# A change to a kernel

A Trainium2 kernel in raw Bass. Each change is traced through the code before it is run; then its result is given, and at the end why.

## The inputs

From the reference program:

~~~python
D_MODEL = 2048
BATCH = 1
SEQ = 256
DEPTH = 1
DEC_BATCH = 8
DEC_SEQ = 1
PAST_LEN = 256
PAGE_SIZE = 128
D_MIX = D_MODEL
D_ATTN = D_MIX // 2
D_SSM = D_MIX - D_ATTN
N_HEADS = 16
HEAD_DIM = D_ATTN // N_HEADS
N_KV = 4
GQ = N_HEADS // N_KV
D_KV = N_KV * HEAD_DIM
CMP_BLOCK = 32
CMP_STRIDE = 16
SEL_BLOCK = 64
N_SEL = 8
WINDOW = 512
Q_BLOCK = 128
FORCE = 1e4
SSM_GROUP = 16
N_SSM_GROUPS = D_SSM // SSM_GROUP
SSM_STATE = 64
MEM_LEN = 256
X_HEADS = 4
X_HEAD_DIM = D_MODEL // X_HEADS
PEER_KEYS = 128
N_EXPERTS = PEER_KEYS * PEER_KEYS
PEER_HEADS = 8
PEER_QDIM = 256
PEER_TOPK = 16
PEER_BLOCK = 128
D_IN = D_ATTN + 6 * D_KV + 3 * N_HEADS + D_SSM
EPS = 1e-6
NEG = -1e30
TINY = 1e-30
kernel_name = "hybrid_nsa_s5_peer_step"
F32 = jnp.float32
~~~

The reference program's inputs, by name, type and shape:

~~~text
x_prompt: float32 [1, 256, 2048]
x_sample: float32 [8, 1, 2048]
mem_prompt: float32 [1, 256, 2048]
cache_k_cmp: float32 [1, 20, 128, 4, 64]
cache_v_cmp: float32 [1, 20, 128, 4, 64]
cache_k_sel: float32 [1, 20, 128, 4, 64]
cache_v_sel: float32 [1, 20, 128, 4, 64]
cache_k_win: float32 [1, 8, 256, 4, 64]
cache_v_win: float32 [1, 8, 256, 4, 64]
state_s5_re: float32 [1, 8, 64, 64]
state_s5_im: float32 [1, 8, 64, 64]
cache_mem_k: float32 [1, 8, 256, 4, 512]
cache_mem_v: float32 [1, 8, 256, 4, 512]
page_table: int32 [8, 2]
g_mix: float32 [1, 2048]
w_in: float32 [1, 2048, 3632]
w_cmp_k: float32 [1, 4, 32]
w_cmp_v: float32 [1, 4, 32]
lam_re: float32 [1, 64, 64]
lam_im: float32 [1, 64, 64]
log_dt: float32 [1, 64]
b_re: float32 [1, 64, 64, 16]
b_im: float32 [1, 64, 64, 16]
c_re: float32 [1, 64, 16, 64]
c_im: float32 [1, 64, 16, 64]
d_skip: float32 [1, 1024]
w_glu: float32 [1, 1024, 1024]
g_attn_out: float32 [1, 1024]
g_ssm_out: float32 [1, 1024]
w_out: float32 [1, 2048, 2048]
g_x: float32 [1, 2048]
g_mem: float32 [1, 2048]
w_xq: float32 [1, 2048, 2048]
w_xk: float32 [1, 2048, 2048]
w_xv: float32 [1, 2048, 2048]
w_xo: float32 [1, 2048, 2048]
g_ffn: float32 [1, 2048]
w_pq: float32 [1, 2048, 2048]
peer_k1: float32 [1, 128, 128]
peer_k2: float32 [1, 128, 128]
peer_u: float32 [1, 16384, 2048]
peer_v: float32 [1, 16384, 2048]
g_final: float32 [2048]
~~~

## The kernel

This version passes the check below. Parts that the changes do not touch are left out, as marked.

~~~python
from contextlib import ExitStack
import numpy as np
import concourse.bass as bass
from concourse import mybir
ALU = mybir.AluOpType
ACT = mybir.ActivationFunctionType
AXX = mybir.AxisListType.X
F32 = mybir.dt.float32
I32 = mybir.dt.int32
U32 = mybir.dt.uint32
P = 128
D = 2048
KT = D // P
TP, TS = 256, 8
NT = TP + TS
# ... lines 16 to 25 left out
ST = GROUPS * SN // P
PH, PK, TOPK = 8, 128, 16
SLOTS = PH * TOPK
# ... lines 29 to 31 left out
Q0, K_CMP, V_CMP, K_SEL, V_SEL, K_WIN, V_WIN, U0, NZ = 0, 8, 10, 12, 14, 16, 18, 20, 28
# ... lines 33 to 75 left out
INS = {
# ... lines 77 to 79 left out
    "s5_par": (P, 3, ST), "s5_b": (P, 2, ST * 32), "s5_c": (P, 2, ST * 32), "s5_h0": (P, 2, ST * TS),
# ... lines 81 to 97 left out
    def wait(self, n=None):
        self.eng.wait_ge(self.sem, self.loop + (self.n if n is None else n))
def build(nc, A):
    with ExitStack() as ctx:
# ... lines 102 to 104 left out
        def S(name):
            if name not in sems:
                sems[name] = ctx.enter_context(nc.semaphore("s_" + name))
            return sems[name]
        bank = [ctx.enter_context(nc.psum_tensor(f"bank{i}", [P, 512], F32)) for i in range(8)]
# ... lines 110 to 114 left out
        y_t = sb("y_t", KT * NT)
        z_t = sb("z_t", NZ * NT)
        gate = sb("gate", NT)
        ring = sb("ring", 4 * D)
# ... lines 119 to 125 left out
        s5p = sb("s5p", 2 * ST)
# ... lines 127 to 136 left out
        X = x_t[:, 0:KT * NT].rearrange("p (t n) -> p t n", n=NT)
        M = m_t[:, :].rearrange("p (t n) -> p t n", n=TP)
        Y = y_t[:, :].rearrange("p (t n) -> p t n", n=NT)
        Z = z_t[:, :].rearrange("p (t n) -> p t n", n=NT)
        R = ring[:, :].rearrange("p (s t n) -> p s t n", s=4, n=P)
        MK = mk_t[:, :].rearrange("p (t n) -> p t n", n=TP)
        MV = mv_n[:, :].rearrange("p (b n) -> p b n", b=QB)
        segs = [("z", NZ), ("gate", 1), ("xk", 16), ("xv", 16), ("dk", 8), ("glu", 4), ("dv", 4), ("out", 16),
# ... lines 145 to 150 left out
        for seg, n in segs:
# ... lines 152 to 154 left out
            for j in range(n):
# ... lines 156 to 159 left out
                last = j | 1 if seg == "xv" else (j + 1) * per.get(seg, 1) - 1
                users.append(("tile", tiles + last + 1) if gemm else (seg + "_used", j + 1))
                at += 1
            tiles += n * per.get(seg, 1) if gemm else 0
            if seg == "gate":
# ... lines 165 to 177 left out
        def sp_stream(sp):
# ... lines 179 to 181 left out
            def stream(seg, src, cols=D):
                n = dict(segs)[seg]
                s0 = start[seg]
                def load(j, k):
                    sp.dma_start(ring[:, k * D:k * D + cols], src(j)).then_inc(S(f"full{k}"), 16)
# ... lines 187 to 191 left out
                if n > 4:
                    with sp.Fori(1, n // 4) as i:
                        for k in range(4):
                            last = k | 1 if seg == "xv" else k
                            if seg in ("mk", "mv"):
                                sp.wait_ge(S(seg + "_used"), i * 4 + (k - 3))
                            else:
                                sp.wait_ge(S("tile"), i * 4 + (tiles_before[seg] + last - 3))
# ... lines 200 to 203 left out
            stream("gate", lambda j: A["w_gate"], KT * 48)
# ... lines 205 to 220 left out
        def pe_norm(pe, tag, sq, t, bk=7):
            n = sq.shape[2]
            for k in range(t):
                if k % (t // 4) == 0:
                    pe.wait_ge(S(tag + "_sq"), k // (t // 4) + 1)
                last = pe.matmul(bank[bk][:, 0:n], lhsT=cc("ones"), rhs=sq[:, k, :], start=(k == 0), stop=(k == t - 1))
            last.then_inc(S(tag + "_sum"), 1)
        def dve_norm(dve, tag, dst, src, t, g0, ro=0):
# ... lines 229 to 232 left out
            for k in range(t):
                dve.scalar_tensor_tensor(out=dst[:, k, :], in0=src[:, k, :], scalar=gain[:, g0 + k:g0 + k + 1],
                                         in1=rst[:, ro + NT:ro + NT + n], op0=ALU.mult, op1=ALU.mult).then_inc(S(tag + "_x"), 1)
        SQ = Y
        MSQ, MSUM = y_t[:, 2048:2048 + TP], y_t[:, 2304:2304 + TP]
        def dve_mem_squares(dve):
            do = Counted(dve, S("mem_acc"))
            dve.wait_ge(S("ld_m"), 16)
            do(dve.tensor_tensor(MSUM, M[:, 0, :], M[:, 0, :], ALU.mult))
            for t in range(1, KT):
                if t > 1:
                    do.wait()
                do(dve.tensor_tensor(MSQ, M[:, t, :], M[:, t, :], ALU.mult))
                do.wait()
                do(dve.tensor_tensor(MSUM, MSUM, MSQ, ALU.add))
            assert do.n == 2 * KT - 1
        def pe_gemm(pe, seg, src, kts, ready=None, after={}):
            n, base = dict(segs)[seg], tiles_before[seg]
            peeled = max(after) // 4 * 4 + 4 if after else 4
            if base:
                pe.wait_ge(S("evac"), base)
            for k in range(peeled):
                s = arrived(pe, seg, k)
                if k >= 4:
                    pe.wait_ge(S("evac"), base + k - 3)
                for t in range(kts):
                    if ready and k == 0 and t < ready[2]:
                        pe.wait_ge(S(ready[0]), t + ready[1])
                    mm = pe.matmul(bank[k % 4][:, 0:src.shape[2]], lhsT=R[:, s, t, :], rhs=src[:, t, :],
# ... lines 262 to 265 left out
            with pe.Fori(peeled // 4, n // 4) as i:
                for k in range(4):
                    s, by, v = full[seg, k]
                    pe.wait_ge(S(by), i * 16 + v)
                    pe.wait_ge(S("evac"), i * 4 + (base + k - 3))
                    for t in range(kts):
                        mm = pe.matmul(bank[k][:, 0:src.shape[2]], lhsT=R[:, s, t, :], rhs=src[:, t, :],
                                       start=(t == 0), stop=(t == kts - 1))
                    mm.then_inc(S("tile"), 1)
        def copy_gemm(act, seg, dst, func=ACT.Copy):
            n, base = dict(segs)[seg] * per.get(seg, 1), tiles_before[seg]
            with act.Fori(0, n // 4) as i:
                for k in range(4):
                    act.wait_ge(S("tile"), i * 4 + (base + k + 1))
                    act.activation(dst[:, bass.ds(i * 4 + k, 1), :].rearrange("p a n -> p (a n)"),
                                   bank[k][:, 0:dst.shape[2]], func).then_inc(S("evac"), 1)
        SQX = z_t[:, 0:KT * NT]
        RMIX = rst[:, NT:2 * NT]
        def dve_z_tile(dve, n):
            dve.wait_ge(S("tile"), n + 1)
            dve.tensor_tensor(Z[:, n, :], bank[n % 4][:, 0:NT], RMIX, ALU.mult).then_inc(S("evac"), 1)
        def dve_z_rest(dve, first):
            with dve.Fori(first // 4, NZ // 4) as i:
                for k in range(4):
                    dve.wait_ge(S("tile"), i * 4 + (k + 1))
                    dve.tensor_tensor(Z[:, bass.ds(i * 4 + k, 1), :].rearrange("p a n -> p (a n)"),
                                      bank[k][:, 0:NT], RMIX, ALU.mult).then_inc(S("evac"), 1)
# ... lines 293 to 305 left out
        def add_gemm(dve, seg, tag):
            n, base = dict(segs)[seg], tiles_before[seg]
            dve.memset(SUM, 0.0).then_inc(S(tag + "_acc"), 1)
            with dve.Fori(0, n // 4) as i:
                for k in range(4):
                    at_ = H[:, bass.ds(i * 4 + k, 1), :].rearrange("p a n -> p (a n)")
                    dve.wait_ge(S("tile"), i * 4 + (base + k + 1))
                    dve.tensor_tensor(at_, at_, bank[k][:, 0:NT], ALU.add).then_inc(S("evac"), 1)
# ... lines 314 to 316 left out
        def act_squares(act, seg, tag):
            n, base = dict(segs)[seg], tiles_before[seg]
            with act.Fori(0, n // 4) as i:
                for k in range(4):
                    act.wait_ge(S("evac"), i * 4 + (base + k + 1))
# ... lines 322 to 327 left out
                .then_inc(S(tag + "_rms"), 1)
        def pe_sum(pe, tag, squares, count):
            pe.wait_ge(S(tag + "_acc"), count)
            pe.matmul(bank[7][:, 0:squares.shape[1]], lhsT=cc("ones"), rhs=squares, start=True, stop=True)\
                .then_inc(S(tag + "_sum"), 1)
        def W(i):
            return x_t[:, i * 256:(i + 1) * 256]
# ... lines 335 to 341 stand in the diff
        BBAR = mk_t[:, D:2 * D].rearrange("p (c j n) -> p c j n", c=2, n=32)
        BT = b_st[:, :].rearrange("p (c t n) -> p c t n", c=2, n=P)
        CT = c_st[:, :].rearrange("p (c j n) -> p c j n", c=2, n=32)
        H0 = s5s[:, 0:2 * ST * TS].rearrange("p (c j b) -> p c j b", c=2, b=TS)
        BU = s5s[:, 2 * ST * TS:4 * ST * TS].rearrange("p (c j b) -> p c j b", c=2, b=TS)
        HS = s5s[:, 4 * ST * TS:6 * ST * TS].rearrange("p (c j b) -> p c j b", c=2, b=TS)
        TMP = s5s[:, 6 * ST * TS:8 * ST * TS].rearrange("p (c j b) -> p c j b", c=2, b=TS)
        def dve_s5_parameters(dve):
# ... lines 350 to 358 left out
            do(dve.tensor_scalar(pr(4), pr(4), MAGIC, None, ALU.subtract))
            do.wait()
            do(dve.scalar_tensor_tensor(out=pr(5), in0=pr(2), scalar=1 / (2 * np.pi), in1=pr(4),
                                        op0=ALU.mult, op1=ALU.subtract))
# ... lines 363 to 368 left out
            do(dve.tensor_scalar(pr(11), pr(9), 1.0, None, ALU.subtract))
# ... lines 370 to 378 left out
            do(dve.tensor_tensor(pr(18), pr(18), pr(19), ALU.subtract))
# ... lines 380 to 386 left out
            t1 = y_t[:, 0:1024].rearrange("p (j n) -> p j n", n=32)
            t2 = y_t[:, 1024:2048].rearrange("p (j n) -> p j n", n=32)
            for part, (f1, f2, op) in enumerate(((fr, fi, ALU.subtract), (fi, fr, ALU.add))):
                if part:
# ... lines 391 to 394 left out
                do(dve.tensor_tensor(BBAR[:, part], t1, t2, op))
# ... lines 396 to 415 left out
        def act_b_transposes(act):
            for n in range(4):
                act.wait_ge(S("b_turned"), n + 1)
                act.activation(b_st[:, n * 512:(n + 1) * 512], bank[4 + n][:, :], ACT.Copy).then_inc(S("b_kept"), 1)
        DV, PO, AC = 13, 9, 3
        BANKS_READ, WR, GR_AT, ROT, HR_AT = 6, 8, 10, 12, 13
        def pool_s5_table(pool, j):
            f = pr(5)[:, j:j + 1]
            base = j * PO
# ... lines 425 to 430 left out
            pool.tensor_scalar(ROUND, ROUND, MAGIC, None, ALU.subtract).then_inc(S("s5_tab"), 1)
            pool.wait_ge(S("s5_tab"), 4 * j + 3)
            pool.tensor_tensor(FRAC, PROD, ROUND, ALU.subtract).then_inc(S("s5_tab"), 1)
        def act_s5_table(act, j):
            act.wait_ge(S("s5_tab"), 4 * j + 4)
            if j >= 2:
                act.wait_ge(S("s5_dve"), DV * (j - 2) + ROT)
                act.wait_ge(S("s5_im"), 5 * (j - 2) + 2)
            if j >= 1:
                act.wait_ge(S("s5_act"), AC * j)
            act.activation(ABS, FRAC, ACT.Abs).then_inc(S("s5_act"), 1)
# ... lines 442 to 460 stand in the diff
            do(dve.tensor_tensor(M1, c, br, ALU.mult))
# ... lines 462 to 469 stand in the diff
            if j >= 1:
                dve.wait_ge(S("s5_im"), 5 * (j - 1) + 2)
            do.wait(7)
            r = pr(3)[:, j:j + 1].to_broadcast([P, TP])
            do(dve.tensor_tensor_scan(GR, r, M1, 0.0, ALU.mult, ALU.add))
            do.wait(8)
            do(dve.tensor_tensor_scan(GI, r, M3, 0.0, ALU.mult, ALU.add))
            do.wait(9)
# ... lines 478 to 516 stand in the diff
        def dve_s5_samples(dve):
            do = Counted(dve, S("s5_smp"))
            ar = pr(9).unsqueeze(2).to_broadcast([P, ST, TS])
            ai = pr(10).unsqueeze(2).to_broadcast([P, ST, TS])
            dve.wait_ge(S("s5_dve"), DV * ST)
            for part, (x, y, op) in enumerate(((ar, ai, ALU.subtract), (ai, ar, ALU.add))):
                if part:
                    do.wait()
# ... lines 525 to 527 left out
                do(dve.tensor_tensor(HS[:, part], TMP[:, 0], TMP[:, 1], op))
                do.wait()
                do(dve.tensor_tensor(HS[:, part], HS[:, part], BU[:, part], ALU.add))
            ds = gain[:, D_SKIP:D_SKIP + 8].unsqueeze(2).to_broadcast([P, 8, TS])
            do(dve.tensor_tensor(Y[:, 8:16, TP:NT], Z[:, U0:NZ, TP:NT], ds, ALU.mult))
# ... lines 533 to 535 left out
                                 bank[6][:, 0:8 * TS].rearrange("p (q b) -> p q b", b=TS), ALU.add))
        def pe_s5_samples(pe):
            pe.wait_ge(S("s5_y"), 8)
            pe.wait_ge(S("s5_smp"), 8)
            for j in range(ST):
                jj, q = j % 4, j // 4
                for part in range(2):
                    mm = pe.matmul(bank[6][32 * jj:32 * jj + 32, q * TS:(q + 1) * TS], lhsT=CT[:, part, j, :],
# ... lines 544 to 570 stand in the diff
                pe_sum(pe, "mix", SQX[:, 0:NT], 5)
            def b_and_mem():
                pe_b_transposes(pe)
                pe.wait_ge(S("b_kept"), 4)
                pe_sum(pe, "mem", MSUM, 2 * KT - 1)
            pe_gemm(pe, "z", X, KT, ready=("xg", 1, KT), after={1: mix_sum, 7: b_and_mem})
# ... lines 577 to 593 stand in the diff
            for q in range(4):
                act.wait_ge(S(f"ld_x{q}"), 16)
                act.activation(SQX[:, 4 * q * NT:4 * (q + 1) * NT], h_t[:, 4 * q * NT:4 * (q + 1) * NT], ACT.Square)\
                    .then_inc(S("mix_sq"), 1)
            act.wait_ge(S("ld_c"), 16)
            act_s5_parameters(act)
            act_root(act, "mix", NT, D)
            act_b_transposes(act)
            act_root(act, "mem", TP, D, ro=2 * NT)
            act.wait_ge(S("gate_raw"), 1)
# ... lines 604 to 611 stand in the diff
        def dve_front(dve):
            dve.wait_ge(S("ld_g"), 16)
            for t in range(KT):
                if t % 4 == 0:
                    dve.wait_ge(S(f"ld_x{t // 4}"), 16)
                dve.tensor_scalar(X[:, t, :], H[:, t, :], gain[:, G_MIX + t:G_MIX + t + 1], None, ALU.mult)\
                    .then_inc(S("xg"), 1)
            assert dve_s5_parameters(dve) == PAR_DONE
            dve.wait_ge(S("mix_rms"), 1)
            dve.reciprocal(RMIX, rst[:, 0:NT]).then_inc(S("mix_r"), 1)
            dve.wait_ge(S("mix_r"), 1)
            for n in range(4):
                dve_z_tile(dve, n)
            dve_mem_squares(dve)
            for n in range(4, 8):
                dve_z_tile(dve, n)
            dve_norm(dve, "mem", M, M, KT, G_MEM, ro=2 * NT)
# ... lines 629 to 635 stand in the diff
                    dve_s5_skip(dve, j // 4 - 1)
            dve_s5_skip(dve, 7)
            dve_s5_samples(dve)
        def pool_front(pool):
            pool.dma_start(par[:, :], A["s5_par"].rearrange("p c j -> p (c j)")).then_inc(S("ld_s5"), 16)
            pool.wait_ge(S("ld_x3"), 16)
            pool.dma_start(mk_t[:, 0:D], A["s5_b"].rearrange("p c n -> p (c n)")).then_inc(S("ld_s5"), 16)
            pool.dma_start(c_st[:, :], A["s5_c"].rearrange("p c n -> p (c n)")).then_inc(S("ld_s5"), 16)
# ... lines 644 to 653 left out
            for n in range(ST + 1):
                if n < ST:
                    pool_s5_table(pool, n)
                if n == 1:
                    pool.dma_start(A["z_kv"].rearrange("t p n -> p t n"), Z[:, K_CMP:U0, :]).then_inc(S("z_stored"), 16)
                if n >= 1:
                    pool_s5(pool, n - 1)
            pool.wait_ge(S("s5_im"), 5 * ST)
            pool.dma_start(A["s5_p"], s5p[:, :]).then_inc(S("stored"), 16)
            pool.wait_ge(S("s5_smp"), 8)
            pool.dma_start(A["s5_s"], s5s[:, 4 * ST * TS:6 * ST * TS]).then_inc(S("stored"), 16)
            pool.wait_ge(S("evac"), tiles_before["glu"])
# ... lines 666 to 676 left out
        def dve_compress(do, src, dst, first=0):
# ... lines 678 to 688 left out
            return do(do.eng.tensor_tensor(dst, hv[:, :, 0, 0:NC], hv[:, :, 1, 1:NC + 1], ALU.add))
# ... lines 690 to 711 left out
        def pe_by_token(pe):
            pe_row_weights(pe)
            for b in range(QB):
                for n, t in enumerate((V_SEL, V_SEL + 1, V_WIN, V_WIN + 1)):
                    tr = pe.transpose(bank[4 + b][:, n * P:(n + 1) * P], Z[:, t, b * P:(b + 1) * P], ident)
                tr.then_inc(S("bt_pe"), 1)
            pe.wait_ge(S("s5_smp"), 10)
            for b in range(QB):
                pe.transpose(bank[6][:, b * 48:(b + 1) * 48], gate[0:48, b * P:(b + 1) * P], ident[0:48, 0:48])
            pe.transpose(bank[6][0:TS, 96:144], gate[0:48, TP:NT], ident[0:48, 0:48]).then_inc(S("bt_pe"), 1)
            pe_mem_tile(pe, ST - 3)
# ... lines 723 to 728 left out
            for n, t in enumerate((K_WIN, K_WIN + 1, V_SEL, V_SEL + 1, V_WIN, V_WIN + 1)):
                tr = pe.transpose(bank[4 + n // 4][0:TS, n % 4 * P:(n % 4 + 1) * P], Z[:, t, TP:NT], ident)
# ... lines 731 to 734 left out
            pe_mem_tile(pe, ST - 2)
# ... lines 736 to 739 left out
            for qb in range(QB):
                for t in range(8):
                    mm = pe.matmul(bank[5 + qb][:, t * 32:(t + 1) * 32], lhsT=Z[:, t, qb * P:(qb + 1) * P],
                                   rhs=CKZ[:, t // 4].rearrange("p e n -> p (e n)"), start=True, stop=True)
                mm.then_inc(S("c_s"), 1)
            pe_mem_tile(pe, ST - 1)
            pe.wait_ge(S("evac"), tiles_before["glu"] - 2)
        def act_by_token(act):
            act.wait_ge(S("s5_cs"), 1)
            for b in range(QB):
                act.wait_ge(S("bt_pe"), b + 1)
                act.activation(VN[:, b, :], bank[4 + b][:, :], ACT.Copy).then_inc(S("bt_act"), 1)
            act.wait_ge(S("bt_pe"), 3)
            act.activation(gn[:, 0:96], bank[6][:, 0:96], ACT.Copy).then_inc(S("bt_act"), 1)
            act.activation(gn[0:TS, 96:144], bank[6][0:TS, 96:144], ACT.Copy).then_inc(S("bt_act"), 1)
            act_mem_tile(act, ST - 4)
            act_mem_tile(act, ST - 3)
            act.wait_ge(S("bt_pe"), 4)
            act.activation(CVN, bank[7][0:NC, 0:256], ACT.Copy).then_inc(S("bt_act"), 1)
            act.wait_ge(S("bt_pe"), 5)
            act.wait_ge(S("s5_im"), 5 * ST)
            act.activation(NEW[:, 0:512], bank[4][0:TS, :], ACT.Copy).then_inc(S("bt_act"), 1)
            act.activation(NEW[:, 512:768], bank[5][0:TS, 0:256], ACT.Copy).then_inc(S("bt_act"), 1)
            act_mem_tile(act, ST - 2)
            act_mem_tile(act, ST - 1)
# ... lines 765 to 767 left out
        def dve_by_token(dve):
# ... lines 769 to 772 left out
            dve_compress(do, lambda kv, hp: Z[:, K_CMP + 2 * kv + hp, 0:TP].rearrange("p (g c j) -> p g c j", g=2, j=STRIDE), CK)
# ... lines 774 to 787 left out
        def dve_compressed(dve):
            dve.wait_ge(S("s5_im"), 5 * ST)
# ... lines 790 to 797 left out
            for qb in range(QB):
# ... lines 799 to 805 left out
                do(dve.tensor_tensor(w, w, cm.unsqueeze(2).to_broadcast([P, HEADS, 16]), ALU.subtract))
# ... lines 807 to 826 left out
        def act_compressed(act):
            for qb in range(QB):
                act.wait_ge(S("c_t"), qb + 1)
                act.activation(CPT[qb], bank[3 + qb][:, 0:256], ACT.Copy).then_inc(S("c_pt"), 1)
# ... lines 831 to 838 left out
        def pe_scores(pe, u):
# ... lines 840 to 843 left out
            q = Z[r, 4 * hp + g, qb * P:(qb + 1) * P]
            pe.matmul(bank[u % 2][:, 0:nk], lhsT=q, rhs=Z[r, K_SEL + hp, 0:nk], start=True, stop=True)
            pe.matmul(bank[u % 2][:, 256:256 + nk], lhsT=q, rhs=Z[r, K_WIN + hp, 0:nk], start=True, stop=True)\
# ... lines 847 to 897 left out
        def act_keep(act, u):
# ... lines 899 to 902 left out
            act.activation(PT[b][:, 0:2 * nk], bank[3 + u % 2][:, 0:2 * nk], ACT.Copy).then_inc(S("att_pt"), 1)
        def pe_values(pe, u):
            qb, hp, g, hh, nk, _ = unit(u)
            b, pair = u % 3, u // 2
# ... lines 907 to 911 left out
            if pair >= 2:
                pe.wait_ge(S("att_o"), pair - 1)
            out = bank[5 + pair % 2][64 * hh:64 * hh + 64, 0:P]
            n = nk // P
            pe.matmul(out, lhsT=CVZ[:, hp, g, hh, :], rhs=CPT[qb][:, hp * P:(hp + 1) * P], start=True, stop=False,
                      tile_position=(0, 64 * hh))
            for r in range(2):
                for k in range(n):
                    mm = pe.matmul(out, lhsT=VN[:, k, r * 256 + kv:r * 256 + kv + HD],
                                   rhs=PT[b][:, (r * n + k) * P:(r * n + k + 1) * P], start=False,
                                   stop=(r == 1 and k == n - 1), tile_position=(0, 64 * hh))
            mm.then_inc(S("att_pv"), 1)
        def act_attended(act, pair):
            qb, hp, g = unit(2 * pair)[:3]
            act.wait_ge(S("att_pv"), 2 * (pair + 1))
            act.activation(Y[:, 4 * hp + g, qb * P:(qb + 1) * P], bank[5 + pair % 2][:, 0:P], ACT.Copy)\
# ... lines 928 to 942 left out
        def dve_sample_queries(dve):
            dve.memset(x_t[:, 3600:4112], 0.0).then_inc(S("qz"), 1)
            dve.wait_ge(S("qz"), 1)
            for hh in range(2):
                r = slice(64 * hh, 64 * hh + 64)
                for c in range(2):
                    for hp in range(2):
                        a = c * 80 + hp * 40 + hh * 4
                        dve.tensor_copy(QZ[r, :, a:a + 4],
                                        Z[r, 4 * hp:4 * hp + 4, TP + c:NT:2].rearrange("p g b -> p b g")).then_inc(S("qz"), 1)
# ... lines 953 to 961 left out
        def pool_caches(pool):
            pool.wait_ge(S("idx"), 3)
            for b in range(TS):
                free(pool, start["dk"] + b)
                s, by, _ = full["dk", b]
                at_ = lambda o, n=256: ring[:, s * D + o:s * D + o + n]
# ... lines 968 to 972 left out
            for b in range(TS):
# ... lines 974 to 976 left out
                at_ = lambda o, n=256: ring[:, s * D + b % 2 * 1024 + o:s * D + b % 2 * 1024 + o + n]
# ... lines 978 to 985 left out
        def dve_sample_compress(dve, b):
# ... lines 987 to 992 left out
            dve_compress(do, lambda kv, hp: ring[:, s * D + 1536:s * D + 2048].rearrange(
                "p (g h c j) -> p g h c j", g=2, h=2, j=STRIDE)[:, :, hp], CKS[:, :, b, :], 2)
        def pe_sample_scores(pe, b):
            if b == 0:
                pe.wait_ge(S("qz"), 9)
                pe.wait_ge(S("evac"), tiles_before["glu"])
# ... lines 999 to 1001 left out
            pages = ring[:, s * D:s * D + 1024].rearrange("p (m h n) -> p m h n", m=4, h=2)
            raw = ring[:, s * D + 1024:s * D + 1536].rearrange("p (m h n) -> p m h n", m=2, h=2)
            pe.wait_ge(S("cmp_s"), COMPRESSED_V * (b + 1))
            for hp in range(2):
                first, last = (b % 2 == 0 and hp == 0), (b % 2 == 1 and hp == 1)
                at_ = dict(tile_position=(0, rows.start), skip_group_check=True)
                pe.matmul(bank[2][rows, :], lhsT=qs(hp, b), rhs=pages[:, :, hp, :], start=first, stop=last, **at_)
                pe.matmul(bank[7][rows, 0:PAST], lhsT=qs(hp, b), rhs=raw[:, :, hp, :], start=first, stop=last, **at_)
                mm = pe.matmul(bank[7][rows, PAST:PAST + 2], lhsT=qs(hp, b), rhs=Z[:, K_SEL + hp:K_WIN + hp + 1:4, TP + b],
                               start=False, stop=last, **at_)
            mm.then_inc(S("dk_used"), 1)
        def pe_sample_turn(pe):
# ... lines 1014 to 1023 left out
            pe.wait_ge(S("evac"), tiles_before["glu"])
            for n in range(8):
                s = arrived(pe, "glu", n // 2)
                if n >= 4:
                    pe.wait_ge(S("evac"), tiles_before["glu"] + n - 3)
                for t in range(8):
                    mm = pe.matmul(bank[n % 4][:, 0:NT], lhsT=R[:, s, n % 2 * 8 + t, :], rhs=Y[:, 8 + t, :],
                                   start=(t == 0), stop=(t == 7))
                mm.then_inc(S("tile"), 1)
            pe.wait_ge(S("evac"), tiles_before["out"])
# ... lines 1034 to 1041 left out
        def act_sample_scores(act):
            act.wait_ge(S("dec_pe"), 1)
            act.wait_ge(S("cmp_s"), COMPRESSED_V * TS)
            for n in range(4):
                act.activation(CVS[:, n * 512:(n + 1) * 512], bank[(0, 1, 5, 6)[n]][0:NC, :], ACT.Copy).then_inc(S("dec_act"), 1)
# ... lines 1047 to 1054 left out
            for c in range(2):
                w = slice(48 * c, 48 * c + 16)
                act.activation(PZ[:, :, :, w], bank[3][:, :].rearrange("p (m b c n) -> p m b c n", m=4, b=4, c=2)[:, :, :, c],
                               ACT.Copy).then_inc(S("dec_act"), 1)
                act.activation(PZC[:, :, w], bank[4][0:NC, 0:P].rearrange("p (b c n) -> p b c n", b=4, c=2)[:, :, c],
                               ACT.Copy).then_inc(S("dec_act"), 1)
            act.activation(PTN, bank[4][0:TS, P:3 * P], ACT.Copy).then_inc(S("dec_act"), 1)
# ... lines 1062 to 1065 left out
            for hh in range(2):
                r = slice(64 * hh, 64 * hh + 64)
                act.activation(Y[r, 0:8, TP:NT].rearrange("p (h g) b -> p h g b", h=2), o[r, :, 4 * hh:4 * hh + 4, :],
                               ACT.Copy).then_inc(S("dec_out"), 1)
        def dve_sample_weights(dve):
# ... lines 1071 to 1107 left out
            assert do.n == 19
            dve.wait_ge(S("evac"), tiles_before["out"])
# ... lines 1110 to 1117 left out
        def pe_sample_values(pe):
# ... lines 1119 to 1122 left out
            for b in range(TS):
                s = arrived(pe, "dv", b // 2)
                rows, c = slice(32 * (b // 2), 32 * (b // 2) + 32), b % 2 * 32
                at_ = dict(start=False, tile_position=(0, rows.start), skip_group_check=True)
                for m in range(4):
                    pe.matmul(bank[5][rows, 0:256], lhsT=PZ[:, m, b // 2, c:c + 32],
                              rhs=ring[:, s * D + b % 2 * 1024 + m * 256:s * D + b % 2 * 1024 + (m + 1) * 256],
# ... lines 1130 to 1143 left out
        def pe_cross(pe):
            pe.wait_ge(S("evac"), tiles_before["xo"])
# ... lines 1146 to 1162 left out
            def sample_keys(j):
# ... lines 1164 to 1167 left out
                for hh in range(2):
                    for d in range(4):
                        t = 4 * hh + d
                        mm = pe.matmul(bank[3][32 * d:32 * d + 32, 0:MEM], lhsT=QX[half][:, t, 32 * b:32 * b + 32],
                                       rhs=ring[:, s * D + t * 256:s * D + (t + 1) * 256],
                                       start=(j == 0 and hh == 0), stop=(j == 15 and hh == 1), tile_position=(0, 32 * d))
# ... lines 1174 to 1197 left out
            for j in range(16):
                b, m = j // 2, j % 2
                s = arrived(pe, "mv", j)
                for h in range(XH):
                    r = b * XH + h
                    mm = pe.matmul(bank[3][32 * h:32 * h + 32, :], lhsT=PX[:, m, 32 * r:32 * r + 32],
                                   rhs=ring[:, s * D + h * XD:s * D + (h + 1) * XD],
                                   start=(j == 0), stop=(j == 15), tile_position=(0, 32 * h))
# ... lines 1206 to 1211 left out
        def dve_sample_xq(dve):
            dve.wait_ge(S("evac"), tiles_before["xo"])
# ... lines 1214 to 1252 left out
        def act_cross(act):
            def keep(u):
# ... lines 1255 to 1258 left out
                act.activation(XT[h % 2][:, :, qb * P:(qb + 1) * P],
                               bank[2][:, 0:256].rearrange("p (m n) -> p m n", m=2), ACT.Copy).then_inc(S("x_pt"), 1)
# ... lines 1261 to 1270 left out
            act.activation(XK, bank[3][:, 0:MEM], ACT.Copy).then_inc(S("xs_k"), 1)
# ... lines 1272 to 1277 left out
            for h in range(XH):
                act.activation(PX[:, :, 32 * h::129], bank[2][:, 0:64].rearrange("p (m b h) -> p h m b", m=2, h=XH)[:, h],
                               ACT.Copy).then_inc(S("xs_act"), 1)
            act.wait_ge(S("mv_used"), 16)
            for n in range(2):
                act.activation(XSO2[n], bank[3][:, n * 256:(n + 1) * 256], ACT.Copy).then_inc(S("xs_act"), 1)
            y = Y[:, :, TP:NT].rearrange("p (h d) b -> p d b h", h=XH)
            for n in range(2):
                act.wait_ge(S("xs_pe"), 2 + n)
                act.activation(y[:, 2 * n:2 * n + 2], bank[n][:, 0:256].rearrange("p (d h b) -> p d b h", d=2, h=XH)[:, :, 0:TS],
                               ACT.Copy).then_inc(S("xs_out"), 1)
        def pe_middle(pe):
# ... lines 1290 to 1304 left out
            pe_norm(pe, "att", X[:, 0:8, :], 8)
# ... lines 1306 to 1308 left out
            pe_gemm(pe, "xq", X, KT, ready=("x_x", 2, KT))
# ... lines 1310 to 1315 left out
        def act_middle(act):
# ... lines 1317 to 1331 left out
            act_norm(act, "att", Y[:, 0:8, :], X[:, 0:8, :], 8, 1024)
# ... lines 1333 to 1338 left out
        def dve_middle(dve):
# ... lines 1340 to 1352 left out
            dve_norm(dve, "x", X, H, KT, G_X)
# ... lines 1354 to 1358 left out
        def pool_middle(pool):
            pool_new_rows(pool)
            pool_caches(pool)
            pool.wait_ge(S("evac"), tiles_before["xq"])
# ... lines 1363 to 1377 left out
        RETRIEVAL = [(0, 2 * q, 2 * q + 2, q * marks(2)[2], h_t[:, 512 + q % 2 * 512:1024 + q % 2 * 512], h_t[:, 1536:2048])
# ... lines 1379 to 1420 left out
        def act_by_rows(act):
            act.wait_ge(S("m_stored"), 32)
            for blk, n in enumerate(BLOCKS):
                for q in range(4):
                    act.wait_ge(S("hn_pe"), 4 * blk + q + 1)
                    act.activation(HN[blk][0:n, q * 512:(q + 1) * 512], bank[4 + q][0:n, :], ACT.Copy).then_inc(S("hn_act"), 1)
# ... lines 1427 to 1442 left out
        def pe_queries(pe):
            base = tiles_before["pq"]
            for n in range(16):
                s = arrived(pe, "pq", n)
                pe.wait_ge(S("evac"), base + max(n - 3, 0))
# ... lines 1448 to 1456 left out
                if n >= 4 and n % 4 == 0:
                    pe.wait_ge(S("evac"), base + n)
                    pe_key_scores(pe, 0, n // 4 - 1, 3 + n // 4)
            pe.wait_ge(S("evac"), base + 16)
            pe_key_scores(pe, 0, 3, 7)
        def act_queries(act):
            base = tiles_before["pq"]
            for n in range(16):
                act.wait_ge(S("tile"), base + n + 1)
                act.activation(XQ[:, n, :], bank[n % 4][:, 0:NT], ACT.Copy).then_inc(S("evac"), 1)
# ... lines 1467 to 1469 left out
            act.activation(QS.rearrange("p (c h t) -> p c h t", c=2, h=PH),
                           XQ[:, :, TP:NT].rearrange("p (h c) t -> p c h t", c=2), ACT.Copy).then_inc(S("qs"), 1)
        def act_scores(act, q):
# ... lines 1473 to 1475 left out
            act.activation(RETRIEVAL[q][4], bank[4 + q][:, :], ACT.Copy).then_inc(S("sco_act"), 1)
# ... lines 1477 to 1491 left out
        def act_keys(act, blk):
            n, lo = BLOCKS[blk], (blk - 1) * D
            for q in range(4):
                act.wait_ge(S("sco_pe"), 4 * blk + q + 1)
                act.activation(x_t[0:n, lo + q * 512:lo + (q + 1) * 512], bank[q][0:n, :], ACT.Copy).then_inc(S("sco_act"), 1)
        def act_samples_keys(act):
            act.wait_ge(S("sco_pe"), 9)
            act.activation(x_t[0:PH * TS, D:D + 256], bank[0][0:PH * TS, 0:256], ACT.Copy).then_inc(S("sco_act"), 1)
        def dve_sixteen(do, n, src, work, groups, width, val, ix):
            r, eng = slice(0, n), do.eng
            def part(t, m, w=width):
# ... lines 1503 to 1517 left out
        def dve_keys(dve, i):
            blk, h0, h1, base, sco, _ = RETRIEVAL[i]
# ... lines 1520 to 1526 left out
        def dve_candidates(dve, i):
            blk, h0, h1, base, sco, cand = RETRIEVAL[i]
# ... lines 1529 to 1544 left out
        def dve_experts(dve, i):
            blk, h0, h1, base = RETRIEVAL[i][:4]
# ... lines 1547 to 1599 left out
        def act_samples_expand(act):
            act.wait_ge(S("ex_pe"), 1)
            for q in range(4):
                act.activation(XN[2][:, q * 512:(q + 1) * 512], bank[4 + q][:, :], ACT.Copy).then_inc(S("ex_act"), 1)
# ... lines 1604 to 1626 left out
        ALL = PAIRS + N_DVE
# ... lines 1628 to 1636 left out
        def pool_gathers(pool, use, v_use):
# ... lines 1638 to 1679 left out
            for part in range(PARTS):
                pool.wait_ge(S("tk"), RETRIEVAL[PARTS + part][3] + marks(2)[2])
# ... lines 1682 to 1741 left out
        def act_first_diagonals(act):
            act.wait_ge(S("wgt"), 1)
            for j in range(4):
                act.activation(DIAG[j], ident, ACT.Copy, scale=WGT[0][:, j:j + 1]).then_inc(S("dg"), 1)
# ... lines 1746 to 1765 left out
        def pe_sums1(pe):
            first, last = SLOTS // 4, ALL // 4 - 1
# ... lines 1768 to 1833 left out
        def sp_peer(sp):
            sp.wait_ge(S("xn"), 6)
            sp.dma_start(GB, A["g_final"].partition_broadcast(P)).then_inc(S("ld_last"), 16)
            for turn, blk in enumerate((0, 2, 1)):
                sp.wait_ge(S("y"), 2 * turn + 2)
                dst = A["y_p"][blk * P:(blk + 1) * P, :] if blk < 2 else A["y_s"]
                sp.dma_start(dst, HN[blk][0:BLOCKS[blk], :]).then_inc(S("y_stored"), 16)
# ... lines 1841 to 1981 left out
        "s5_c": np.stack([groups(a[n][0].transpose(0, 2, 1)) for n in ("c_re", "c_im")], 1),
# ... lines 1983 to 2014 left out
~~~

## The check

Each version is built for the chip and then run in the instruction-level simulator with its race detector on. The run must end, and the outputs must be finite and agree with the reference within bounds. A version can fail by a data race, a semaphore race, a deadlock, NaN or inf, wrong values, a read of memory that it has not written, or a refusal by the build. The simulator fills memory that was never written with NaN and refuses most reads of bytes that still belong to an earlier tile. The race detector takes semaphore waits and drains, with what follows from them, as order. Queue order serves between TensorE's matmuls and transposes, except in the row-tile case below; on another engine it does not order a compute instruction's write after an earlier compute instruction's read, whatever the distance. It also counts as data races, when nothing orders them, two engines on one PSUM bank and 32-partition quadrant, reads included; two matmuls from different row tiles of one tiling mode into one bank and quadrant; and two Pool instructions in which different Q7 cores both read or both write the same 16 partitions, the cores being counted from each operand's start partition. A wait on an engine's compute instruction covers its earlier compute instructions. Most reads of SBUF or PSUM bytes last written under another tensor's name are refused, padding included.

## Change 1, to the kernel above

~~~diff
--- before.py
+++ after.py
@@ -335,7 +335,11 @@
         COS, SIN = (W(0), W(1)), (W(2), W(3))
         ROUND, PROD, FRAC, ABS = W(4), W(5), W(6), W(7)
         M1, M2, M3, M4, GR, GI, N1 = (W(8 + i) for i in range(7))
-        HR, HI = (W(15), W(16)), (W(17), W(18))
+        DEEP = 6
+        HR = [W(15), W(16)] + [y_t[:, k * 256:(k + 1) * 256] for k in range(4)]
+        HI = [W(17), W(18)] + [y_t[:, k * 256:(k + 1) * 256] for k in range(4, 8)]
+        def turned_out(j):
+            return (j - DEEP) // 4 + 1
         def pr(i):
             return prm[:, i * ST:(i + 1) * ST]
         BRAW = mk_t[:, 0:D].rearrange("p (c j n) -> p c j n", c=2, n=32)
@@ -442,19 +446,22 @@
             act.activation(SIN[j % 2], FRAC, ACT.Sin, scale=TWO_PI).then_inc(S("s5_act"), 1)
             act.wait_ge(S("s5_act"), AC * j + 1)
             act.activation(COS[j % 2], ABS, ACT.Sin, scale=-TWO_PI, bias=cc("half_pi")).then_inc(S("s5_act"), 1)
-        def pe_s5_input(pe, j):
-            jj, q = j % 4, j // 4
-            if j >= 1:
-                pe.wait_ge(S("s5_dve"), DV * (j - 1) + BANKS_READ)
+        def pe_s5_input(pe, pair):
+            q = pair // 2
+            if pair >= 1:
+                pe.wait_ge(S("s5_dve"), DV * (2 * pair - 1) + BANKS_READ)
             for part in range(2):
-                mm = pe.matmul(bank[4 + part][:, 0:NT], lhsT=BT[32 * jj:32 * jj + 32, part, q, :],
-                               rhs=Z[32 * jj:32 * jj + 32, U0 + q, :], start=True, stop=True, tile_position=(32 * jj, 0))
+                for odd in range(2):
+                    jj = pair % 2 * 2 + odd
+                    mm = pe.matmul(bank[2 + 2 * odd + part][:, 0:NT], lhsT=BT[32 * jj:32 * jj + 32, part, q, :],
+                                   rhs=Z[32 * jj:32 * jj + 32, U0 + q, :], start=True, stop=True, tile_position=(32 * jj, 0))
             mm.then_inc(S("s5_bu"), 1)
         def dve_s5(dve, j):
             do = Counted(dve, S("s5_dve"), DV * j)
             c, s = COS[j % 2], SIN[j % 2]
-            br, bi = bank[4][:, 0:TP], bank[5][:, 0:TP]
-            dve.wait_ge(S("s5_bu"), j + 1)
+            pr_, pi_ = bank[2 + 2 * (j % 2)], bank[3 + 2 * (j % 2)]
+            br, bi = pr_[:, 0:TP], pi_[:, 0:TP]
+            dve.wait_ge(S("s5_bu"), j // 2 + 1)
             dve.wait_ge(S("s5_act"), AC * (j + 1))
             if j >= 1:
                 do.wait(0)
@@ -462,8 +469,8 @@
             do(dve.tensor_tensor(M2, s, bi, ALU.mult))
             do(dve.tensor_tensor(M3, c, bi, ALU.mult))
             do(dve.tensor_tensor(M4, s, br, ALU.mult))
-            do(dve.tensor_copy(BU[:, 0, j, :], bank[4][:, TP:NT]))
-            do(dve.tensor_copy(BU[:, 1, j, :], bank[5][:, TP:NT]))
+            do(dve.tensor_copy(BU[:, 0, j, :], pr_[:, TP:NT]))
+            do(dve.tensor_copy(BU[:, 1, j, :], pi_[:, TP:NT]))
             do.wait(4)
             do(dve.tensor_tensor(M1, M1, M2, ALU.add))
             do(dve.tensor_tensor(M3, M3, M4, ALU.subtract))
@@ -478,39 +485,42 @@
             do(dve.tensor_tensor(M2, c, GR, ALU.mult))
             do.wait(10)
             do(dve.tensor_tensor(M4, s, GI, ALU.mult))
-            if j >= 2:
-                dve.wait_ge(S("s5_c"), j - 1)
-                dve.wait_ge(S("s5_im"), 5 * (j - 2) + 5)
+            if j >= DEEP:
+                dve.wait_ge(S("s5_c"), turned_out(j))
+                dve.wait_ge(S("s5_im"), 5 * (j - DEEP) + 5)
             do.wait(12)
-            do(dve.tensor_tensor(HR[j % 2], M2, M4, ALU.subtract))
+            do(dve.tensor_tensor(HR[j % DEEP], M2, M4, ALU.subtract))
         def pool_s5(pool, j):
             do = Counted(pool, S("s5_im"), 5 * j)
             c, s = COS[j % 2], SIN[j % 2]
             pool.wait_ge(S("s5_dve"), DV * j + GR_AT)
             if j >= 1:
                 do.wait(0)
-            if j >= 2:
-                pool.wait_ge(S("s5_c"), j - 1)
+            h = HI[j % DEEP]
+            if j >= DEEP:
+                pool.wait_ge(S("s5_c"), turned_out(j))
             do(pool.tensor_tensor(N1, s, GR, ALU.mult))
-            do(pool.tensor_tensor(HI[j % 2], c, GI, ALU.mult))
-            do.wait()
-            do(pool.tensor_tensor(HI[j % 2], N1, HI[j % 2], ALU.add))
-            do.wait()
-            do(pool.tensor_copy(s5p[:, ST + j:ST + j + 1], HI[j % 2][:, TP - 1:TP]))
+            do(pool.tensor_tensor(h, c, GI, ALU.mult))
+            do.wait()
+            do(pool.tensor_tensor(h, N1, h, ALU.add))
+            do.wait()
+            do(pool.tensor_copy(s5p[:, ST + j:ST + j + 1], h[:, TP - 1:TP]))
             pool.wait_ge(S("s5_dve"), DV * j + HR_AT)
-            do(pool.tensor_copy(s5p[:, j:j + 1], HR[j % 2][:, TP - 1:TP]))
-        def pe_s5_output(pe, j):
-            jj, q = j % 4, j // 4
-            pe.wait_ge(S("s5_dve"), DV * j + HR_AT)
-            pe.wait_ge(S("s5_im"), 5 * j + 3)
-            if jj == 0 and q >= 1:
+            do(pool.tensor_copy(s5p[:, j:j + 1], HR[j % DEEP][:, TP - 1:TP]))
+        def pe_s5_output(pe, q):
+            last = 4 * q + 3
+            pe.wait_ge(S("s5_dve"), DV * last + HR_AT)
+            pe.wait_ge(S("s5_im"), 5 * last + 3)
+            if q >= 1:
                 pe.wait_ge(S("s5_y"), q)
             for part, h in enumerate((HR, HI)):
-                mm = pe.matmul(bank[6][32 * jj:32 * jj + 32, 0:TP], lhsT=CT[:, part, j, :], rhs=h[j % 2],
-                               start=(part == 0), stop=(part == 1), tile_position=(0, 32 * jj))
+                for jj in range(4):
+                    j = 4 * q + jj
+                    mm = pe.matmul(bank[6][32 * jj:32 * jj + 32, 0:TP], lhsT=CT[:, part, j, :], rhs=h[j % DEEP],
+                                   start=(part == 0), stop=(part == 1), tile_position=(0, 32 * jj))
             mm.then_inc(S("s5_c"), 1)
         def dve_s5_skip(dve, q):
-            dve.wait_ge(S("s5_c"), 4 * q + 4)
+            dve.wait_ge(S("s5_c"), q + 1)
             dve.scalar_tensor_tensor(out=Y[:, 8 + q, 0:TP], in0=Z[:, U0 + q, 0:TP],
                                      scalar=gain[:, D_SKIP + q:D_SKIP + q + 1], in1=bank[6][:, 0:TP],
                                      op0=ALU.mult, op1=ALU.add).then_inc(S("s5_y"), 1)
@@ -544,27 +554,33 @@
                                    rhs=HS[:, part, j, :], start=(part == 0), stop=(part == 1),
                                    tile_position=(0, 32 * jj))
             mm.then_inc(S("s5_cs"), 1)
+        def mem_bank(n):
+            return bank[(0, 1, 7)[n % 3] if n < ST - LATE else (1, 0, 2, 3)[n - ST + LATE]][:, 0:TP]
         def pe_mem_tile(pe, n):
             base = tiles_before["xk"]
-            pe.wait_ge(S("evac"), base + n - 3)
+            pe.wait_ge(S("evac"), base + max(n - 2 if n < ST - LATE else n - 1, 0))
             if n < 16:
                 s = arrived(pe, "xk", n)
                 for t in range(KT):
-                    mm = pe.matmul(bank[n % 4][:, 0:TP], lhsT=R[:, s, t, :], rhs=M[:, t, :],
+                    mm = pe.matmul(mem_bank(n), lhsT=R[:, s, t, :], rhs=M[:, t, :],
                                    start=(t == 0), stop=(t == KT - 1))
             else:
                 pair, b = (n - 16) // 2, n % 2
                 s = arrived(pe, "xv", 2 * pair)
                 arrived(pe, "xv", 2 * pair + 1)
                 for t in range(KT):
-                    mm = pe.matmul(bank[n % 4][:, 0:TP], lhsT=M[:, t, b * P:(b + 1) * P], rhs=R[:, s:s + 2, t, :],
+                    mm = pe.matmul(mem_bank(n), lhsT=M[:, t, b * P:(b + 1) * P], rhs=R[:, s:s + 2, t, :],
                                    start=(t == 0), stop=(t == KT - 1))
             mm.then_inc(S("tile"), 1)
         def act_mem_tile(act, n):
             act.wait_ge(S("tile"), tiles_before["xk"] + n + 1)
             dst = MK[:, n, :] if n < 16 else MV[:, n % 2, (n - 16) // 2 * TP:((n - 16) // 2 + 1) * TP]
-            act.activation(dst, bank[n % 4][:, 0:TP], ACT.Copy).then_inc(S("evac"), 1)
+            act.activation(dst, mem_bank(n), ACT.Copy).then_inc(S("evac"), 1)
+        MEM_AT = [0]
+        for _pair in range(ST // 2):
+            MEM_AT.append(MEM_AT[-1] + (1 if _pair % 4 == 1 else 2))
         LATE = 4
+        assert MEM_AT[-1] == ST - LATE
         def pe_front(pe):
             def mix_sum():
                 pe.wait_ge(S("ld_c"), 16)
@@ -577,17 +593,18 @@
             pe.wait_ge(S("evac"), NZ)
             s = arrived(pe, "gate", 0)
             for t in range(KT):
-                mm = pe.matmul(bank[3][0:48, 0:NT], lhsT=ring[:, s * D + t * 48:s * D + (t + 1) * 48], rhs=X[:, t, :],
+                mm = pe.matmul(bank[6][0:48, 0:NT], lhsT=ring[:, s * D + t * 48:s * D + (t + 1) * 48], rhs=X[:, t, :],
                                start=(t == 0), stop=(t == KT - 1))
             mm.then_inc(S("tile"), 1)
             pe.wait_ge(S("mem_x"), KT + 1)
-            for j in range(ST):
-                pe_s5_input(pe, j)
-                if j < ST - LATE:
-                    pe_mem_tile(pe, j)
-                if j >= 1:
-                    pe_s5_output(pe, j - 1)
-            pe_s5_output(pe, ST - 1)
+            for pair in range(ST // 2):
+                pe_s5_input(pe, pair)
+                pe_mem_tile(pe, MEM_AT[pair])
+                if pair >= 2 and pair % 2 == 0:
+                    pe_s5_output(pe, pair // 2 - 1)
+                for n in range(MEM_AT[pair] + 1, MEM_AT[pair + 1]):
+                    pe_mem_tile(pe, n)
+            pe_s5_output(pe, ST // 4 - 1)
             pe_mem_tile(pe, ST - 4)
             pe_s5_samples(pe)
         def act_front(act):
@@ -604,8 +621,9 @@
             act.activation(gate[0:48, :], gate[0:48, :], ACT.Sigmoid).then_inc(S("evac"), 1)
             for j in range(ST):
                 act_s5_table(act, j)
-                if 1 <= j <= ST - LATE:
-                    act_mem_tile(act, j - 1)
+                if j % 2:
+                    for n in range(MEM_AT[j // 2], MEM_AT[j // 2 + 1]):
+                        act_mem_tile(act, n)
             act.wait_ge(S("s5_y"), 8)
             act.wait_ge(S("s5_smp"), 10)
             act.activation(Y[:, 8:16, :], Y[:, 8:16, :], ACT.Gelu_apprx_tanh).then_inc(S("y_gelu"), 1)
@@ -629,7 +647,7 @@
             dve_index(dve)
             dve_z_rest(dve, 8)
             dve.wait_ge(S("tile"), NZ + 1)
-            dve.tensor_tensor(gate[0:48, :], bank[3][0:48, 0:NT], RMIX[0:48, :], ALU.mult).then_inc(S("gate_raw"), 1)
+            dve.tensor_tensor(gate[0:48, :], bank[6][0:48, 0:NT], RMIX[0:48, :], ALU.mult).then_inc(S("gate_raw"), 1)
             for j in range(ST):
                 dve_s5(dve, j)
                 if j >= 5 and j % 4 == 1:
~~~

### Trace

1. The diff, in order.
 - HR and HI grow from 2 to 6 slots. Slots 0 and 1 stay in `x_t`; slots 2..5 go to `y_t` cols 0:1024 (HR) and 1024:2048 (HI). `turned_out` is new.
 - `pe_s5_input` takes a pair: four matmuls into banks 2,4,3,5, and one `s5_bu` per pair.
 - `dve_s5` reads banks 2/3 (even j) or 4/5 (odd j); the HR reuse wait changes.
 - `pool_s5`: HI slot and reuse wait change.
 - `pe_s5_output` takes a group of four tiles; one `s5_c` per group. `dve_s5_skip` waits `q + 1`.
 - `mem_bank`: banks 0,1,7 for n<28, then 1,0,2,3; the `evac` waits change. `MEM_AT` is new.
 - `pe_front` and `act_front` loops are reordered. The gate matmul and its DVE read move from bank 3 to bank 6.

2. Constants. The state has 64 groups of 64, so ST = 32 and there are 16 pairs. `MEM_AT` adds 1 when `_pair % 4 == 1`, else 2: 4·1 + 12·2 = 28 = ST − LATE, so the assert holds. The list is 0,2,3,5,7,9,10,12,14,16,17,19,21,23,24,26,28. `tiles_before["xk"]` is 28 + 1 = 29.

3. New bytes in `y_t`. Who else uses cols 0:2048? `t1` and `t2` in `dve_s5_parameters` do, on DVE. HR[2] is first written at j=2 after `do.wait(12)`, a wait on a DVE count far later than the parameters, so it covers those reads. HI[2] is written by Pool after `pool.wait_ge(S("s5_dve"), DV * j + GR_AT)`, which covers them too. MSQ/MSUM begin at col 2048, and `Y[:, 8 + q, ...]` begins at 8·264 = 2112, so neither overlaps. Later `act_attended` writes Y tiles 0..7, but ACT has by then waited `S("s5_im"), 5 * ST` in `act_by_token` and `att_pv` from PE, which follows the last output matmuls. Where scratch of the left-out lines lies cannot be read.

4. Slot reuse. j=6 overwrites tile 0: `turned_out(6)` = 1, group 0 read. j=9 overwrites tile 3: 3//4+1 = 1. j=10 overwrites tile 4: 2. j=31 overwrites tile 25: 25//4+1 = 7, group 6 (24..27). Pool's copies from HR are covered by `s5_im >= 5*(j-6)+5`. Pool's own HI copies are covered by `do.wait(0)`, meaning `s5_im` at 5j. No slot is overwritten early.

5. Input banks. Pair p waits `DV * (2 * pair - 1) + BANKS_READ`: for p=1 that is tile 1's six reads, which covers tile 0's as well. For p=15 it is tile 29. Could different row tiles meet in one bank? Within a pair bank 2 and 3 get the even row tile, banks 4 and 5 the odd one. Across pairs, bank 2 alternates row 0 and row 64, but the DVE read and its wait lie between. The one `s5_bu` on the last matmul suffices, since the Trainium skill's TensorE page states that matmuls complete in program order. Before pair 0, banks 2,3 held z tiles, closed by `pe.wait_ge(S("evac"), NZ)`; 4,5 held B transposes, closed by `b_kept` 4.

6. Bank 6. The gate matmul follows the same `b_kept` wait. DVE reads the gate from bank 6 before its s5 loop, and output 0 waits `s5_dve >= DV*3+13`, a later DVE count. Output q then waits `s5_y >= q`, so the previous skip has read the bank.

7. Interleaved accumulation in output: part 0 for four jj, then part 1 for four jj. Does a later `start` erase an open group? The outputs are `bank[6][32*jj:32*jj+32]`, one quadrant each, and the Trainium skill's PSUM page puts the cleared region at bank × written quadrants and calls groups in different quadrants independent. The same interleaving over d stands without a group-check override in `sample_keys`. All four use full rows, differing only by column tile. Values stay right.

8. Readiness of a group: `DV*last + HR_AT` covers HR of all four tiles, `5*last + 3` covers the third Pool op of the last tile and all earlier ones. Skip q waits `s5_c >= q+1`, matching one increment per group.

9. Memory banks. Tile n<28 waits `evac >= 29 + max(n-2,0)`, which means tile n−3 is out, exactly the previous holder. Tile 0 waits 29, so the gate sigmoid is done. Bank 7's earlier reader, `act_root(act, "mem", ...)`, precedes that sigmoid on ACT, so tile 2 is safe. Tail: tile 28 in bank 1 (prior holder 25) waits for tiles 0..26; tile 29 in bank 0 (prior 27) waits for 0..27. Tiles 30 and 31 take banks 2,3, whose s5 reads are covered by `s5_smp` 8. Bank 7's last tile 26 is out before tile 28 starts, ahead of the `bank[7][0:NC, 0:256]` use. The wait for `tiles_before["glu"] - 2` lets tiles 30,31 stay open while 28,29 (banks 1,0) are out, which suits `bank[u % 2]` in `pe_scores`.

10. Deadlock by hand.
 - Pair 0: input, tiles 0,1. ACT evacuates 0,1 after table 1.
 - Pair 1: input needs tile 1's reads, hence table 1. Tile 2 needs no evacuation of a memory tile.
 - Pair 2: tile 3 needs tile 0 out; output 0 needs DVE/Pool tile 3, whose table 3 precedes ACT's evacuation of tile 2, already issued. Tile 4 follows.
 - ACT at j=5 waits for tiles 3,4, both issued in pair 2; DVE 4 and 5 need no `s5_c`.
 - DVE skip 0, after tile 5, needs output 0, which waits on nothing later than tile 3.
 - Pair 4: input needs tile 7, which needs `s5_c` 1, already given. Output 1 needs `s5_y` 1 from j=5.
 - Pair 6: tile 10 needs tile 7 out, evacuated at j=9.
 - Pair 14: tile 24 needs tile 21 out (j=25); output 6 needs tile 27 and skip 5 (j=25).
 - Pair 15: tile 27 needs tile 24 out (j=29). Output 7 needs tile 31, which needs `s5_c` 7, and skip 6 at j=29. Tile 28 needs tile 26 out, after table 31.
 No cycle appears.

11. Was the ring stream disturbed? `tile` still increments in n order 0..31, so SP's counts keep their meaning; xv tiles still wait both halves through `arrived`.

12. Shapes and names: `mem_bank(n)` is [P,256], matching both operands; `LATE` is bound before any call. New Pool operands are SBUF only, all start at partition 0. `pr_` does not shadow `pr`, so `pr(3)` still works.

13. Forecast. The riskiest new access is HR/HI in `y_t`; within the printed lines it is closed by `do.wait(12)`, the `GR_AT` wait, and `turned_out`. The remaining risk is unseen scratch or bank use in left-out lines. No fault was met, so a pass is expected.

Verdict before the run: it passes the check (chance of passing: 83 in 100).

### Result

The version passed the check. It also gave the right result on a Trainium2 chip.

## Why change 1 passed

A near version failed with a data race:

~~~text
PsumBankConflict: PSUM bank conflict (core 0): DVE READ(bank3) and the earlier PE WRITE(bank3) both use PSUM bank 3, partitions 0-31, and nothing orders them: the earlier instruction is PE instruction #485 and engine DVE is only synchronized with PE instructions through #482.
Prior Instruction I-851 :  PE Matmult out=[dt.float32@bank3_set:[[512, 128], [1, 264]]] in=[dt.float32@sb_z_t_set+5280:[[7392, 32], [1, 264]], dt.float32@sb_b_st_set+1024:[[2048, 32], [1, 128]]] start_tensor_calc=True stop_tensor_calc=True tile_size=(32, 128) tile_position=(0, 0) 
[cut]
~~~

From that version to this one:

~~~diff
--- before.py
+++ after.py
@@ -594,5 +594,5 @@
             s = arrived(pe, "gate", 0)
             for t in range(KT):
-                mm = pe.matmul(bank[3][0:48, 0:NT], lhsT=ring[:, s * D + t * 48:s * D + (t + 1) * 48], rhs=X[:, t, :],
+                mm = pe.matmul(bank[6][0:48, 0:NT], lhsT=ring[:, s * D + t * 48:s * D + (t + 1) * 48], rhs=X[:, t, :],
                                start=(t == 0), stop=(t == KT - 1))
             mm.then_inc(S("tile"), 1)
@@ -648,5 +648,5 @@
             dve_z_rest(dve, 8)
             dve.wait_ge(S("tile"), NZ + 1)
-            dve.tensor_tensor(gate[0:48, :], bank[3][0:48, 0:NT], RMIX[0:48, :], ALU.mult).then_inc(S("gate_raw"), 1)
+            dve.tensor_tensor(gate[0:48, :], bank[6][0:48, 0:NT], RMIX[0:48, :], ALU.mult).then_inc(S("gate_raw"), 1)
             for j in range(ST):
                 dve_s5(dve, j)
~~~

The easiest place to break is the gate's PSUM bank. `pe_s5_input` now opens pair 0 with writes to banks 2, 4, 3, 5. After the z tiles PE waits only `pe.wait_ge(S("evac"), NZ)`, for the gate's weights in `arrived(pe, "gate", 0)`, and `pe.wait_ge(S("mem_x"), KT + 1)`. The first NZ `evac` increments come from the z tiles and the `mem_x` increments from `dve_norm`, which DVE runs before its gate read, so none of these waits covers that read.

In the near version the gate sat in bank 3. The message's PE write #485 reads `z_t` at 5280 = 20·264 (`U0`) and `b_st` at 1024 with `tile_position=(0, 0)`: it is the j = 0, part 1 matmul. The two versions differ only in the gate's bank, so the DVE read is the gate's `tensor_tensor`. DVE is synchronized only through #482, which fits the last gate matmul: #485 is the third matmul of pair 0, after those into banks 2 and 4.

Here the gate uses `bank[6]`. Its earlier reads by ACT are closed by `pe.wait_ge(S("b_kept"), 4)`. The next PE write there is output 0, behind `DV * last + HR_AT` = 13·3 + 13 = 52, a DVE count after the gate read. The rule is the check's: two engines on one bank and quadrant need an order; the Trainium skill's PSUM page calls such an overlap a hardware error.

In the kernel before the change, the gate's bank 3 was next written by memory tile 3, whose wait `base + n - 3` = 29 includes the gate sigmoid's `evac`.

The trace in hindsight. The forecast was right. Step 6 decided it: the gate in bank 6 follows `b_kept` 4, and output 0 waits for DVE count 52, after the gate read. It did not name the hazard of bank 3 that the move avoids, though step 5 lists that bank's new users. The counts recompute: 28 early memory tiles, `turned_out` 1, 1, 2, 7, and the waits of pairs 0 to 15. Steps 3, 9 and 13 rest partly on left-out lines: scratch in `y_t`, and the tile counts behind `tiles_before["glu"]`. The pass settles those doubts for the simulator, and the chip run gave the right result.

To carry over. When a change gives a matmul a different PSUM bank, list the bank's last reader on another engine and find a PE wait on a count that comes after that read; a wait on an earlier instruction of the reading engine does not cover it.
